# A change to a kernel

A Trainium2 kernel in raw Bass for eight cores. Each change is traced through the code before it is run; then its result is given, and at the end why.

## The reference

~~~python
import jax, jax.numpy as jnp
from jax import lax
import numpy as np
D_MODEL = 1024
BATCH = 2
SEQ = 8192
DEPTH = 1
CHUNK = 64
N_LEFT_CHUNKS = 8
BAND = (N_LEFT_CHUNKS + 1) * CHUNK
MIX_WIDTH = D_MODEL
CONV_WIDTH = MIX_WIDTH // 2
ATTN_WIDTH = MIX_WIDTH - CONV_WIDTH
HEAD_DIM = 64
N_HEADS = ATTN_WIDTH // HEAD_DIM
CONV_KERNEL = 31
MAX_REL = 128
D_FF = 2816
FFN_CONV_KERNEL = 3
IN_COLS = 2 * CONV_WIDTH + 3 * ATTN_WIDTH
EPS = 1e-6
NEG_INF = -1e30
kernel_name = "chunk_causal_conformer_hybrid_block"
def rms_norm(x, g):
    xf = x.astype(jnp.float32)
    y = xf * lax.rsqrt(jnp.mean(xf * xf, axis=-1, keepdims=True) + EPS)
    return (y * g.astype(jnp.float32)).astype(x.dtype)
def layer_norm(x, g, b):
    xf = x.astype(jnp.float32)
    mu = jnp.mean(xf, axis=-1, keepdims=True)
    xc = xf - mu
    var = jnp.mean(xc * xc, axis=-1, keepdims=True)
    y = xc * lax.rsqrt(var + EPS) * g.astype(jnp.float32) + b.astype(jnp.float32)
    return y.astype(x.dtype)
def causal_depthwise_conv(x, w, b):
    k = w.shape[0]
    c = x.shape[-1]
    y = lax.conv_general_dilated(
        x, w[:, None, :].astype(x.dtype), window_strides=(1,), padding=[(k - 1, 0)],
        dimension_numbers=("NWC", "WIO", "NWC"), feature_group_count=c)
    return y + b.astype(x.dtype)
def conformer_conv_group(a_val, a_gate, dw_w, dw_b, ln_g, ln_b):
    h = a_val * jax.nn.sigmoid(a_gate)
    h = causal_depthwise_conv(h, dw_w, dw_b)
    h = layer_norm(h, ln_g, ln_b)
    return jax.nn.silu(h)
def rel_bias_band(rel_table):
    i = np.arange(CHUNK)[:, None]
    j = np.arange(BAND)[None, :]
    rel = N_LEFT_CHUNKS * CHUNK + i - j
    idx = np.clip(rel, -MAX_REL, MAX_REL) + MAX_REL
    return rel_table[:, idx]
def chunked_band_attention(q, k, v, rel_table):
    b, t, _ = q.shape
    nc = t // CHUNK
    pad = N_LEFT_CHUNKS * CHUNK
    q = q.reshape(b, nc, CHUNK, N_HEADS, HEAD_DIM)
    def band(z):
        z = z.reshape(b, t, N_HEADS, HEAD_DIM)
        z = jnp.pad(z, ((0, 0), (pad, 0), (0, 0), (0, 0)))
        zc = z.reshape(b, nc + N_LEFT_CHUNKS, CHUNK, N_HEADS, HEAD_DIM)
        return jnp.concatenate([zc[:, s:s + nc] for s in range(N_LEFT_CHUNKS + 1)], axis=2)
    kb = band(k)
    vb = band(v)
    scale = HEAD_DIM ** -0.5
    scores = jnp.einsum("bnqhd,bnkhd->bhnqk", q, kb,
                        preferred_element_type=jnp.float32) * scale
    scores = scores + rel_bias_band(rel_table).astype(jnp.float32)[None, :, None]
    key_pos = (jnp.arange(nc)[:, None] - N_LEFT_CHUNKS) * CHUNK + jnp.arange(BAND)[None, :]
    valid = (key_pos >= 0)[None, None, :, None, :]
    scores = jnp.where(valid, scores, NEG_INF)
    p = jax.nn.softmax(scores, axis=-1)
    out = jnp.einsum("bhnqk,bnkhd->bnqhd", p.astype(vb.dtype), vb)
    return out.reshape(b, t, ATTN_WIDTH)
def conv_gated_ffn(u, w_up, dw_w, dw_b, w_down):
    h = u @ w_up
    h = causal_depthwise_conv(h, dw_w, dw_b)
    gate, val = jnp.split(h, 2, axis=-1)
    return (jax.nn.gelu(gate) * val) @ w_down
def setup_inputs(seed: int = 0) -> dict:
    key = jax.random.key(seed)
    ks = jax.random.split(key, 20)
    L = DEPTH
    nrm = jax.random.normal
    f32 = jnp.float32
    return {
        "x": nrm(ks[0], (BATCH, SEQ, D_MODEL), f32),
        "norm_mix_pre": 1.0 + 0.05 * nrm(ks[1], (L, D_MODEL), f32),
        "w_in": nrm(ks[2], (L, D_MODEL, IN_COLS), f32) * D_MODEL ** -0.5,
        "conv_dw_w": nrm(ks[3], (L, CONV_KERNEL, CONV_WIDTH), f32) * CONV_KERNEL ** -0.5,
        "conv_dw_b": 0.01 * nrm(ks[4], (L, CONV_WIDTH), f32),
        "conv_ln_g": 1.0 + 0.05 * nrm(ks[5], (L, CONV_WIDTH), f32),
        "conv_ln_b": 0.01 * nrm(ks[6], (L, CONV_WIDTH), f32),
        "rel_bias": 0.5 * nrm(ks[7], (L, N_HEADS, 2 * MAX_REL + 1), f32),
        "w_out": nrm(ks[8], (L, MIX_WIDTH, D_MODEL), f32) * MIX_WIDTH ** -0.5,
        "norm_mix_post": 1.0 + 0.05 * nrm(ks[9], (L, D_MODEL), f32),
        "norm_ffn_pre": 1.0 + 0.05 * nrm(ks[10], (L, D_MODEL), f32),
        "w_up": nrm(ks[11], (L, D_MODEL, 2 * D_FF), f32) * D_MODEL ** -0.5,
        "ffn_dw_w": nrm(ks[12], (L, FFN_CONV_KERNEL, 2 * D_FF), f32) * FFN_CONV_KERNEL ** -0.5,
        "ffn_dw_b": 0.01 * nrm(ks[13], (L, 2 * D_FF), f32),
        "w_down": nrm(ks[14], (L, D_FF, D_MODEL), f32) * D_FF ** -0.5,
        "norm_ffn_post": 1.0 + 0.05 * nrm(ks[15], (L, D_MODEL), f32),
    }
def reference(x, norm_mix_pre, w_in, conv_dw_w, conv_dw_b, conv_ln_g, conv_ln_b,
              rel_bias, w_out, norm_mix_post, norm_ffn_pre, w_up, ffn_dw_w, ffn_dw_b,
              w_down, norm_ffn_post):
    h = x
    for l in range(DEPTH):
        u = rms_norm(h, norm_mix_pre[l])
        proj = u @ w_in[l]
        a_val, a_gate, q, k, v = jnp.split(
            proj, np.cumsum([CONV_WIDTH, CONV_WIDTH, ATTN_WIDTH, ATTN_WIDTH]).tolist(), axis=-1)
        conv_out = conformer_conv_group(a_val, a_gate, conv_dw_w[l], conv_dw_b[l],
                                        conv_ln_g[l], conv_ln_b[l])
        attn_out = chunked_band_attention(q, k, v, rel_bias[l])
        mixed = jnp.concatenate([conv_out, attn_out], axis=-1) @ w_out[l]
        h = h + rms_norm(mixed, norm_mix_post[l])
        u = rms_norm(h, norm_ffn_pre[l])
        f = conv_gated_ffn(u, w_up[l], ffn_dw_w[l], ffn_dw_b[l], w_down[l])
        h = h + rms_norm(f, norm_ffn_post[l])
    return h
~~~

## The kernel

This version passes the check below. Parts that the changes do not touch are left out, as marked.

~~~python
import numpy as np
from contextlib import ExitStack
import concourse.bass as bass
import concourse.mybir as mybir
from concourse.bass_utils import run_bass_kernel_spmd
F32 = mybir.dt.float32
BF16 = mybir.dt.bfloat16
AF = mybir.ActivationFunctionType
ALU = mybir.AluOpType
D = 1024
NT = 21
NQ = 17
QC = NQ * 128
OWN = 2048
DFF = 2816
EPS = 1e-6
NB = 53200
GR = 128
FINE, FINE_END = 9216, 12288
NH = 260
NO = 257
class Sched:
    def __init__(self, nc, es):
# ... lines 24 to 27 left out
        self.sem = {e: es.enter_context(nc.semaphore("s_" + e)) for e in self.eng}
# ... lines 29 to 51 left out
        def walk(o, d):
            span = sum(s * (n - 1) for s, n in d) + esz
            full = esz
            for s, n in d:
                full *= n
            if not d or full * 2 >= span or span <= 2 * GR:
                runs.append((o, o + span))
                return
            s, n = d[0]
            for i in range(n):
                walk(o + i * s, d[1:])
# ... lines 63 to 74 left out
    def _need(self, e, tok, out):
        if tok is None:
            return
        sem, name, val, peng = tok
        if peng == "pe" and e == "pe":
            return
        if self.known[e].get(name, 0) >= val:
            return
        cur = out.get(name)
        if cur is None or cur[2] < val:
            out[name] = tok
    def _emit_waits(self, e, need):
        kn = self.known[e]
        for name, tok in need.items():
            if kn.get(name, 0) >= tok[2]:
                continue
            self.eng[e].wait_ge(tok[0], tok[2])
            kn[name] = tok[2]
            for n, v in self.snap.get((name, tok[2]), {}).items():
                if kn.get(n, 0) < v:
                    kn[n] = v
# ... lines 96 to 110 left out
    def _record(self, tok, rc, wc):
        for c in rc:
            r = self.rd.get(c)
            if r is None:
                r = self.rd[c] = {}
            cur = r.get(tok[1])
            if cur is None or cur[2] < tok[2]:
                r[tok[1]] = tok
        for c in wc:
            self.wr[c] = tok
            self.rd[c] = {}
    def _cl(self, aps):
        out = []
        for a in aps:
            out += self.cells(a)
        return out
    def op(self, e, fn, reads=(), writes=()):
        rc, wc = self._cl(reads), self._cl(writes)
        self._deps(e, rc, wc)
        ins = fn(self.eng[e])
        self.cnt[e] += 1
        ins.then_inc(self.sem[e], 1)
        tok = (self.sem[e], "s_" + e, self.cnt[e], e)
        self.snap[(tok[1], tok[2])] = dict(self.known[e])
        self._record(tok, rc, wc)
        self.ninst[e] += 1
    def mm(self, fn, reads=(), writes=(), last=True):
        e = "pe"
        rc, wc = self._cl(reads), self._cl(writes)
        self._deps(e, rc, wc)
        ins = fn(self.eng[e])
        self.ninst[e] += 1
        tok = (self.sem[e], "s_pe", self.cnt[e] + 1, e)
        if last:
            self.cnt[e] += 1
            ins.then_inc(self.sem[e], 1)
            self.snap[(tok[1], tok[2])] = dict(self.known[e])
        self._record(tok, rc, wc)
    def dma(self, q, slot, fn, reads=(), writes=()):
        if slot not in self.dsem:
            self.dsem[slot] = [self.es.enter_context(self.nc.semaphore("d_" + slot)), 0]
        rc, wc = self._cl(reads), self._cl(writes)
        self._deps(q, rc, wc, self.dlast.get(slot))
        ins = fn(self.eng[q])
        ds = self.dsem[slot]
        ins.then_inc(ds[0], 16)
        ds[1] += 16
        tok = (ds[0], "d_" + slot, ds[1], None)
        self.dlast[slot] = tok
        self.snap[(tok[1], tok[2])] = dict(self.known[q])
        self._record(tok, rc, wc)
def cat(*lists):
    out = []
    for l in lists:
        out += list(l)
    return out
def build_program():
    nc = bass.Bass("TRN2", target_bir_lowering=False)
    dr = lambda name, shape, dt=F32, kind="ExternalInput": nc.dram_tensor(name, shape, dt, kind=kind).ap()
# ... lines 170 to 184 left out
    h1s = nc.dram_tensor("h1s", [OWN, D], F32).ap()
    scr1 = nc.dram_tensor("scr1", [4, 128, 8, NH], BF16).ap()
    scr2 = nc.dram_tensor("scr2", [4, 8, 128, NO], F32).ap()
    with ExitStack() as es:
        S = Sched(nc, es)
        big = es.enter_context(nc.sbuf_tensor("big", [128, NB], F32))
        PS = es.enter_context(nc.psum_tensor("ps", [128, 8, 512], F32))
        def view(off, shape, dt):
            n = int(np.prod(shape))
            nb = n * (4 if dt == F32 else 2)
            assert off % 4 == 0 and nb % 4 == 0 and off + nb <= NB * 4, (off, nb)
            ap = big[:, off // 4:(off + nb) // 4]
            if dt != F32:
                ap = ap.bitcast(dt)
            if len(shape) == 2:
                ap = ap.rearrange("p (a b) -> p a b", a=shape[0])
            elif len(shape) == 3:
                ap = ap.rearrange("p (a b c) -> p a b c", a=shape[0], b=shape[1])
            return ap
# ... lines 204 to 206 left out
        gbA = view(1024, [1024], F32)
        gbB = view(5120, [1024], F32)
        cvt = view(9216, [40], F32)
        fdw = view(9600, [44, 4], F32)
# ... lines 211 to 215 left out
        def newstat():
            i = stat_i[0]
            stat_i[0] += 1
            assert stat_i[0] <= 448
            return stat[:, i:i + 1]
        E = view(12288, [8, 1024], BF16)
# ... lines 222 to 227 left out
        T = [view(64000 + i * 5120, [20, 16, 8], BF16) for i in range(4)]
# ... lines 229 to 235 left out
        zst = [view(108160 + i * 8320, [8 * NO], F32) for i in range(4)]
        mvr = [view(142080 + i * 1152, [NO], F32) for i in range(2)]
        cb_ring = [view(144384 + i * 1152, [2, NO], BF16) for i in range(3)]
        csq_ring = [view(147840 + i * 1152, [2, NO], BF16) for i in range(3)]
        cs2 = [view(o, [8 * NO], BF16) for o in (142080, 146304, 108160, 116480)]
        etmp = [view(o, [640], F32) for o in (101120, 103680, 60032)]
        uT = {2: view(124800, [8, 512], BF16), 1: view(132992, [8, 128], BF16), 0: view(135040, [8, 512], BF16)}
        for i in range(3):
            uT[3 + i] = view(176256 + i * 8192, [8, 512], BF16)
        W_qkv = view(151680, [8, 1536], BF16)
        wsh = view(200832, [160, 8], BF16)
        mexp = view(203392, [16, 8], BF16)
        W_glu = view(12288, [8, 1024], BF16)
        xring = [view((28672, 64000)[i // 4] + i % 4 * 4096, [1024], F32) for i in range(8)]
        ubr = [view(45056 + i * 2048, [1024], BF16) for i in range(4)]
        sigr = [view(53248 + i * 2048, [512], F32) for i in range(2)]
        junk1 = view(57344, [1024], BF16)
        wst = [view(o, [1024], F32) for o in (84480, 88576, 92672, 96768, 100864, 80384, 143232, 147328)]
        W_out = view(151680, [8, 1024], BF16)
        xt4 = [view(o, [1024], F32) for o in (172160, 176256, 168064)]
        h1r4 = [view(180352 + i * 4096, [1024], F32) for i in range(4)]
        ub4 = [view((196736, 198784, 202880)[i], [1024], BF16) for i in range(3)]
        junk4 = view(200832, [1024], BF16)
        u2T = view(12288, [8, 2052], BF16)
        W_down = view(45184, [22, 1024], BF16)
        act = view(90240, [22, 1024], BF16)
        NRING, PF = 8, 6
        wring = [view(135296 + i * 2048, [8, 128], BF16) for i in range(NRING)]
        tA = [view(151680 + i * 4224, [1026], F32) for i in range(3)]
        tB = view(176256, [1024], F32)
        xsb = [view(164352 + i * 4224, [1026], F32) for i in range(2)]
        h1f = [view(180352 + i * 4096, [1024], F32) for i in range(2)]
        ot = [view(188544 + i * 4096, [1024], F32) for i in range(2)]
        junkF = view(196736, [1024], BF16)
        edge = view(204928, [44, 2], F32)
        w_in_v = w_in_d.rearrange("(k p) c -> p k c", p=128)
        slot_of = lambda w: 12 if w == 0 else (w - 1) % 12
        psb = lambda b: PS[:, b, :]
        psb16 = lambda b: PS[:, b, :].bitcast(BF16)
        ring_i = [0]
        def nbank(n=6):
            i = ring_i[0] % n
            ring_i[0] += 1
            return i
        def rstd_from(ssq, out, n_feat, m=128):
            tmp = newstat()
            S.op("pool", lambda e: e.tensor_scalar(out=tmp[0:m, :], in0=ssq[0:m, :], scalar1=1.0 / n_feat, scalar2=EPS, op0=ALU.mult, op1=ALU.add),
                 [ssq], [tmp])
            S.op("pool", lambda e: e.tensor_tensor(out=out[0:m, :], in0=tmp[0:m, :], in1=nh1[0:m, :], op=ALU.pow), [tmp, nh1], [out])
        order = [5, 6, 7, 8, 9, 10, 11, 12, 4] + list(range(13, 21)) + [0, 1, 2, 3]
        pos = {w: i for i, w in enumerate(order)}
        grp_of = lambda w: 0 if w < 4 else (1 if w == 4 else 2 + (w - 5) // 4)
        g0_of = {0: 0, 1: 4, 2: 5, 3: 9, 4: 13, 5: 17}
        def x_dma(w, after=()):
            i = pos[w] % 8
            S.dma("sp", "xt%d" % i, lambda e: e.dma_start(out=xring[i], in_=xw[w * 128:(w + 1) * 128, :]), after, [xring[i]])
        def s1a(w):
            xt, ub = xring[pos[w] % 8], ubr[pos[w] % 4]
            ssq, r = newstat(), newstat()
            S.op("act", lambda e: e.activation(out=junk1, in_=xt, func=AF.Square, accum_out=ssq), [xt], [junk1, ssq])
            rstd_from(ssq, r, D)
            S.op("dve", lambda e: e.scalar_tensor_tensor(out=ub, in0=xt, scalar=r, in1=gbA, op0=ALU.mult, op1=ALU.mult),
                 [xt, r, gbA], [ub])
        def s1b(w):
            ub = ubr[pos[w] % 4]
            pt = psb16(6 + pos[w] % 2)
            for k in range(8):
                S.mm(lambda e, k=k: e.transpose(out=pt[:, k * 128:(k + 1) * 128], in_=ub[:, k * 128:(k + 1) * 128], identity=ident_b),
                     [ub[:, k * 128:(k + 1) * 128], ident_b], [pt], last=(k == 7))
        def s1c(w, eng="act"):
            pt = psb16(6 + pos[w] % 2)
            g = grp_of(w)
            j = w - g0_of[g]
            dst = uT[g][:, :, j * 128:(j + 1) * 128]
            if eng == "act":
                S.op("act", lambda e: e.copy(out=dst, in_=pt.rearrange("p (k t) -> p k t", k=8)), [pt], [dst])
            else:
                S.op("dve", lambda e: e.tensor_copy(out=dst, in_=pt.rearrange("p (k t) -> p k t", k=8)), [pt], [dst])
        S.op("pool", lambda e: e.memset(nh1, -0.5), [], [nh1])
        def wg_dma(k):
            S.dma("sp", "wg%d" % k, lambda e: e.dma_start(out=wst[k], in_=w_in_v[:, k, 0:1024]), [], [wst[k]])
        def wg_cast(k):
            S.op("dve", lambda e: e.tensor_copy(out=W_glu[:, k, :], in_=wst[k]), [wst[k]], [W_glu[:, k, :]])
        gcols = [((4 + c) * 128, c * 128) for c in range(4)]
        fbanks = list(range(6))
        def glu_first(ks, part):
            c0, N = ((0, 256), (256, 256), (0, 512))[part]
            for k in ks:
                for j in range(6):
                    col = gcols[j // 2][j % 2]
                    b = fbanks[j]
                    S.mm(lambda e, k=k, b=b, col=col: e.matmul(psb(b)[:, c0:c0 + N], lhsT=W_glu[:, k, col:col + 128], rhs=uT[2][:, k, c0:c0 + N],
                                                               start=(k == 0 and part == 0), stop=(k == 7), skip_group_check=True),
                         [W_glu[:, k, col:col + 128], uT[2][:, k, c0:c0 + N]], [psb(b)], last=(k == 7))
        g_row, ones = gbB[0:1, :], view(60032, [128], F32)[0:1, :]
        S.dma("act", "c_g0", lambda e: e.dma_start(out=g_row, in_=gvec_d[0:1, :]), [], [gbB])
        S.op("dve", lambda e: e.memset(ones, 1.0), [], [ones])
        for w in order[:4]:
# ... lines 334 to 341 left out
        for h_ in range(2):
            S.mm(lambda e, h_=h_: e.matmul(psb(4 + h_), lhsT=ones, rhs=g_row[:, h_ * 512:(h_ + 1) * 512], start=True, stop=True),
                 [ones, gbB], [psb(4 + h_)])
        S.op("dve", lambda e: e.tensor_copy(out=gbA.rearrange("p (a b) -> p a b", a=2), in_=PS[:, 4:6, :]), [PS[:, 4:6, :]], [gbA])
        S.op("dve", lambda e: e.tensor_copy(out=ident_b, in_=ident_f), [ident_f], [ident_b])
# ... lines 347 to 367 left out
        def adv_dma():
            if nxt[0] < len(order):
                x_dma(order[nxt[0]])
                nxt[0] += 1
        def adv_a():
            if nxt[1] < len(order):
                s1a(order[nxt[1]])
                nxt[1] += 1
        def hookfn(lim):
            def f():
                if nxt[2] < lim:
                    w = order[nxt[2]]
                    nxt[2] += 1
                    s1b(w)
                    s1c(w)
                    if lim > 8:
                        adv_a()
                        adv_dma()
                    if nxt[3] < 8:
                        k = nxt[3]
                        nxt[3] += 1
                        S.dma("pool", "wq%d" % k, lambda e: e.dma_start(out=W_qkv[:, k, :], in_=w_in_v[:, k, 1024:2560]), [], [W_qkv[:, k, :]])
            return f
        def glu(g, hook, first=False, only=None):
            lo = 96 if g == 1 else 0
            N = 32 if g == 1 else 512
# ... lines 394 to 396 left out
            def fin(c, bg, bv):
                sg = sigr[c % 2][:, :N]
                S.op("act", lambda e: e.activation(out=sg, in_=psb(bg)[:, :N], func=AF.Sigmoid), [psb(bg)], [sg])
                dst = hglu[:, c, :, n0:n0 + nn]
                S.op("dve", lambda e: e.tensor_tensor(out=dst, in0=psb(bv)[:, :N].rearrange("p (n s) -> p s n", s=8),
                                                      in1=sg.rearrange("p (n s) -> p s n", s=8), op=ALU.mult), [psb(bv), sg], [dst])
            def blk(col, b, ks):
                for k in ks:
                    S.mm(lambda e, k=k: e.matmul(psb(b)[:, :N], lhsT=W_glu[:, k, col:col + 128], rhs=rhs(k), start=(k == 0), stop=(k == 7)),
                         [W_glu[:, k, col:col + 128], rhs(k)], [psb(b)], last=(k == 7))
# ... lines 407 to 435 left out
        def build_T(cc):
            dst = T[cc % 4]
            S.op("dve", lambda e: e.tensor_tensor(out=dst, in0=wsh[:, cc * 20:(cc + 1) * 20, :].unsqueeze(2).to_broadcast([128, 20, 16, 8]),
                                                  in1=mexp.unsqueeze(1).to_broadcast([128, 20, 16, 8]), op=ALU.mult), [wsh, mexp], [dst])
# ... lines 440 to 463 left out
        def build_E(h):
            et = etmp[h % 3]
            S.op("act", lambda e: e.activation(out=E[:, h, 0:640], in_=et, func=AF.Exp), [et], [E[:, h, 0:640]])
            if h + 3 < 8:
                S.dma("pool", "eu%d" % (h % 3), lambda e: e.dma_start(out=et, in_=biasT_d[h + 3]), [], [et])
        def copy_E(h):
            S.op("dve", lambda e: e.tensor_copy(out=E[:, h, 640:1024], in_=E[:, h, 0:384]), [E[:, h, 0:384]], [E[:, h, 640:1024]])
# ... lines 471 to 478 left out
            def go():
                if eng == "act":
                    S.op("act", lambda e: e.copy(out=dst, in_=src), [src], [dst])
                else:
                    S.op("dve", lambda e: e.tensor_copy(out=dst, in_=src), [src], [dst])
# ... lines 484 to 487 left out
        def flush(age=0):
            while pend and pend[0][2] <= tick[0] - age:
                pend.pop(0)[1]()
        def proj(g, lo, N, col, bank):
            b = bank()
            for k in range(8):
                S.mm(lambda e, k=k: e.matmul(psb(b)[:, :N], lhsT=W_qkv[:, k, col:col + 128], rhs=uT[g][:, k, lo:lo + N], start=(k == 0), stop=(k == 7)),
                     [W_qkv[:, k, col:col + 128], uT[g][:, k, lo:lo + N]], [psb(b)], last=(k == 7))
            return b
        def qkv(g, bank, eng=None):
            nt = 1 if g == 1 else 4
            N = nt * 128
# ... lines 500 to 527 left out
        QL = 32
# ... lines 529 to 563 left out
        def halo_out():
            b = nbank()
            for c in range(4):
                S.mm(lambda e, c=c: e.transpose(out=psb16(b)[:, c * QL:(c + 1) * QL], in_=htok[0:QL, c * 128:(c + 1) * 128],
                                                identity=ident_b[0:QL, 0:QL]), [htok, ident_b], [psb(b)], last=(c == 3))
            dst = attn_h
            S.op("dve", lambda e: e.tensor_copy(out=dst, in_=psb16(b)[:, 0:4 * QL].rearrange("p (c t) -> p c t", c=4)), [psb(b)], [dst])
# ... lines 571 to 586 left out
        def conv_stats(u):
            for j in range(2):
                blk = 2 * u + j
                for bank, src in ((6, cb_ring[u % 3]), (7, csq_ring[u % 3])):
                    S.mm(lambda e, bank=bank, src=src, j=j: e.matmul(psb(bank)[:, :NO], lhsT=smat, rhs=src[:, j, :], start=(blk == 0), stop=(blk == 31)),
                         [smat, src[:, j, :]], [psb(bank)], last=(j == 1))
# ... lines 593 to 626 left out
        def center(q):
            z = cf[q // 2][:, 4 * (q % 2):4 * (q % 2) + 4, :]
            S.op("dve", lambda e: e.tensor_tensor(out=z, in0=z, in1=mean.unsqueeze(1).to_broadcast([128, 4, NO]), op=ALU.subtract), [z, mean], [z])
        def scale(q):
            z = cf[q // 2][:, 4 * (q % 2):4 * (q % 2) + 4, :]
            S.op("dve", lambda e: e.tensor_tensor(out=z, in0=z, in1=rstdv.unsqueeze(1).to_broadcast([128, 4, NO]), op=ALU.mult), [z, rstdv], [z])
        def z_store(cc):
            S.dma("sp", "cst%d" % cc, lambda e: e.dma_start(out=scr2[cc].rearrange("b q n -> q b n"), in_=cf[cc]),
                  [cf[cc]], [("scr2", cc)])
        def z_load(cc):
            S.dma("sp", "cld%d" % cc, lambda e: e.dma_start(out=zst[cc].rearrange("p (r n) -> p r n", r=8),
                                                            in_=scr2[cc].rearrange("b (c r) n -> (b c) r n", r=8)),
                  [("scr2", cc)], [zst[cc]])
        def silu(cc):
            for q in range(2):
                S.op("act", lambda e, q=q: e.activation(out=cs2[cc][:, 4 * NO * q:4 * NO * (q + 1)], in_=zst[cc][:, 4 * NO * q:4 * NO * (q + 1)], func=AF.Silu,
                                                        scale=cvt[:, 32 + cc:33 + cc], bias=cvt[:, 36 + cc:37 + cc]),
                     [zst[cc], cvt], [cs2[cc]])
        def reorder(cc, q):
            cv = cs2[cc].rearrange("p (r n) -> p r n", r=8)
            S.op("dve", lambda e: e.tensor_copy(out=conv_outT[:, cc, 1024 * q:1024 * (q + 1)].rearrange("p (n r) -> p n r", r=8),
                                                in_=cv[:, :, 1 + 128 * q:129 + 128 * q].rearrange("p r n -> p n r")),
                 [cs2[cc]], [conv_outT[:, cc, 1024 * q:1024 * (q + 1)]])
            if q:
                S.op("dve", lambda e: e.tensor_copy(out=conv_h[:, cc, :].unsqueeze(2), in_=cv[:, 6:8, 0:1]), [cs2[cc]], [conv_h[:, cc, :]])
        def silu_all():
            for cc in range(4):
                silu(cc)
                fill_now[0](2, "dve")
                if 1 <= cc < 3:
                    reorder(cc - 1, 0)
                    reorder(cc - 1, 1)
        hooks, late_hooks = {}, {}
        fill_now = [None]
        def at(step, f, *a, late=False):
            (late_hooks if late else hooks).setdefault(step, []).append(lambda: f(*a))
        CSTEP = [0, 1, 2, 3, 5, 6, 7, 8, 10, 11, 12, 13, 15, 16, 17, 18]
# ... lines 664 to 666 left out
        SIL = 32
        AGE = 2
# ... lines 669 to 676 left out
        def gbank():
            gen_i[0] += 1
            b = 4 + gen_i[0] % 2
            while any(x[0] == b for x in pend):
                pend.pop(0)[1]()
            return b
        PACKS = [(4, [(0, 0, 1), (5, 1, 3)]), (3, [(1, 0, 2), (6, 2, 2)]), (2, [(2, 0, 3), (7, 3, 1)]), (1, [(3, 0, 4)]), (0, [(4, 0, 4)])]
        atok = lambda h: attn_tok[:, :, h * 64:(h + 1) * 64]
        def atok_out(g, c, b=None):
            if b is None:
                b = gbank()
            for n in range(4):
                S.mm(lambda e, n=n: e.transpose(out=psb16(b)[:, n * 128:(n + 1) * 128], in_=attn_tok[:, n, c * 128:(c + 1) * 128], identity=ident_b),
                     [attn_tok[:, n, c * 128:(c + 1) * 128], ident_b], [psb(b)], last=(n == 3))
            dst = attn_outT[:, c, 512 * (g - 2):512 * (g - 1)]
            pend.append((b, lambda: S.op("dve", lambda e: e.tensor_copy(out=dst, in_=psb16(b)[:, 0:512]),
                                         [psb(b)], [dst]), tick[0]))
# ... lines 694 to 697 left out
        NS = len(steps)
        fillers = {g: qkv(g + 1, gbank) for g in (2, 3, 4)}
        cur = [2]
        def fill(n, mode=None):
            flip[1], flip[2] = mode or ("act" if cur[0] == 2 else "alt"), True
            for _ in range(n):
                next(fillers[cur[0]], None)
            flip[2] = False
        fill_now[0] = fill
        def score(si):
            g, hp, pk = steps[si]
            n0 = g0_of[g]
            e0, segs = PACKS[pk]
            pp = sp2[si % 2]
            for hh in range(2):
                p0 = hh * 64
                o_ = 0
                for x, (j, i0, ni) in enumerate(segs):
                    kk = slot_of(n0 - 4 + j) * 128
                    S.mm(lambda e, hh=hh, p0=p0, kk=kk, o_=o_, i0=i0, ni=ni, x=x: e.matmul(
                        pp[:, hh, o_:o_ + ni * 128], lhsT=kT[p0:p0 + 64, hp, kk:kk + 128], rhs=qT[g % 2][p0:p0 + 64, hp, i0 * 128:(i0 + ni) * 128],
                        start=(x == 0), stop=(x == len(segs) - 1), skip_group_check=True),
                         [kT[:, hp, kk:kk + 128], qT[g % 2][:, hp, i0 * 128:(i0 + ni) * 128]], [pp[:, hh, :]],
                         last=(hh == 1 and x == len(segs) - 1))
                    o_ += ni * 128
        def av(si):
            g, hp, pk = steps[si]
            n0 = g0_of[g]
            e0, segs = PACKS[pk]
            pT = pT_ring[si % 3]
            for hh in range(2):
                h = 2 * hp + hh
                x = 0
                for (j, i0, ni) in segs:
                    for i in range(i0, i0 + ni):
                        S.mm(lambda e, hh=hh, h=h, x=x, i=i, j=j: e.matmul(
                            obank[hh][:, i * 65:i * 65 + 65], lhsT=pT[:, hh, x * 128:(x + 1) * 128], rhs=V1[:, slot_of(n0 - 4 + j), h, :],
                            start=(pk == 0 and x == 0), stop=(pk == 4 and x == 3), skip_group_check=True),
                             [pT[:, hh, x * 128:(x + 1) * 128], V1[:, slot_of(n0 - 4 + j), h, :]], [obank[hh]], last=(x == 3))
                        x += 1
            if pk == 4:
# ... lines 739 to 742 left out
                S.op("dve", lambda e: e.tensor_tensor(out=dst.rearrange("p n (h d) -> p h n d", h=2), in0=ov[:, :, :, 0:64],
                                                      in1=rd.to_broadcast([128, 2, 4, 64]), op=ALU.mult), cat(obank, [rden]), [dst])
        def per(s):
            g, si = steps[s][0], s % 20
            if g == 2:
                return 1 if si % 2 == 0 else 0
            if g == 3:
                return 1 if si in (2, 5, 8, 11) else 0
            if g == 4:
                return 1 if si % 5 != 0 and si < 16 else 0
            return 0
        w_out_v = w_out_d.rearrange("(k p) c -> p k c", p=128)
        def load_wout():
            assert next(fillers[4], None) is None
            for k in range(8):
                S.dma("pool", "wo%d" % k, lambda e, k=k: e.dma_start(out=W_out[:, k, :], in_=w_out_v[:, k, :]), [], [W_out[:, k, :]])
            S.dma("act", "c_g2", lambda e: e.dma_start(out=gbA, in_=gvec_d[2:3, :].partition_broadcast(128)), [], [gbA])
            S.dma("act", "c_g1", lambda e: e.dma_start(out=gbB, in_=gvec_d[1:2, :].partition_broadcast(128)), [], [gbB])
        at(59, load_wout, late=True)
        score(0)
        score(1)
        fill(3)
        for s in range(NS):
            cur[0], hp, pk = steps[s]
            e0, segs = PACKS[pk]
            pp, pT = sp2[s % 2], pT_ring[s % 3]
            S.op("act", lambda e: e.activation(out=pT, in_=pp, func=AF.Exp, scale=0.125), [pp], [pT])
            S.op("dve", lambda e: e.tensor_tensor(out=pT, in0=pT, in1=E[:, 2 * hp:2 * hp + 2, e0 * 128:(e0 + 4) * 128], op=ALU.mult),
                 [pT, E[:, 2 * hp:2 * hp + 2, e0 * 128:(e0 + 4) * 128]], [pT])
            for f in hooks.pop(s, []):
# ... lines 773 to 785 left out
        av(NS - 1)
        assert not hooks and not late_hooks
        w_up_v = w_up_d.rearrange("(k p) c -> p k c", p=128)
        w_down_v = w_down_d.rearrange("(f p) c -> p f c", p=128)
        seq = [(H, j, iv) for H in range(2) for j in range(22) for iv in range(2)]
        def load_wup(si):
            H, j, iv = seq[si]
            cbk = (22 + j) if iv else j
            sl = si % NRING
            S.dma("pool", "wup%d" % sl, lambda e: e.dma_start(out=wring[sl], in_=w_up_v[:, :, cbk * 128:(cbk + 1) * 128]), [], [wring[sl]])
        pair = lambda i: 2 * ((i + 1) % 3)
        rows = lambda i: 128 if i else 2
        def a4_s0(i):
            xt, m = xt4[i % 3], rows(i)
            src_x = xw[640 + 128 * (i - 1):640 + 128 * i, :] if i else xw[638:640, :]
            S.dma("sp", "xu%d" % (i % 3), lambda e: e.dma_start(out=xt[0:m, :], in_=src_x), [], [xt])
            for half in range(2):
                bk = pair(i) + half
                for k in range(8):
                    if i:
                        src = (conv_outT if k < 4 else attn_outT)[:, k % 4, 128 * (i - 1):128 * i]
                    else:
                        src = conv_h[:, k, :] if k < 4 else attn_h[:, k - 4, QL - 2:QL]
                    S.mm(lambda e, k=k, half=half, src=src, bk=bk: e.matmul(psb(bk)[0:m, :], lhsT=src, rhs=W_out[:, k, half * 512:(half + 1) * 512],
                                                                            start=(k == 0), stop=(k == 7)),
                         [src, W_out[:, k, half * 512:(half + 1) * 512]], [psb(bk)], last=(k == 7))
        def a4_s1(i):
            m = rows(i)
            pp = PS[0:m, pair(i):pair(i) + 2, :]
            xt, h1 = xt4[i % 3][0:m, :], h1r4[i % 4][0:m, :]
            ssq, r = newstat(), newstat()
            S.op("act", lambda e: e.activation(out=junk4[0:m, :].rearrange("p (a b) -> p a b", a=2), in_=pp, func=AF.Square, accum_out=ssq[0:m, :]),
                 [pp], [junk4, ssq])
            rstd_from(ssq, r, D, m)
            for half in range(2):
                hs = slice(half * 512, (half + 1) * 512)
                S.op("dve", lambda e, half=half, hs=hs: e.scalar_tensor_tensor(out=h1[:, hs], in0=pp[:, half, :], scalar=r[0:m, :], in1=gbB[0:m, hs],
                                                                               op0=ALU.mult, op1=ALU.mult), [psb(pair(i) + half), r, gbB[:, hs]], [h1[:, hs]])
            S.op("dve", lambda e: e.tensor_tensor(out=h1, in0=h1, in1=xt, op=ALU.add), [h1, xt], [h1])
        def a4_s2(i):
            m = rows(i)
            h1, ub = h1r4[i % 4][0:m, :], ub4[i % 3][0:m, :]
            if i >= 1:
                S.dma("sp", "h1w%d" % (i % 4), lambda e: e.dma_start(out=h1s[(i - 1) * 128:i * 128, :], in_=h1), [h1], [("h1s", i - 1)])
            ssq, r = newstat(), newstat()
            S.op("act", lambda e: e.activation(out=junk4[0:m, :], in_=h1, func=AF.Square, accum_out=ssq[0:m, :]), [h1], [junk4, ssq])
            rstd_from(ssq, r, D, m)
            S.op("dve", lambda e: e.scalar_tensor_tensor(out=ub, in0=h1, scalar=r[0:m, :], in1=gbA[0:m, :], op0=ALU.mult, op1=ALU.mult), [h1, r, gbA], [ub])
        def a4_s2b(i):
            m = rows(i)
            ub = ub4[i % 3][0:m, :]
            pt = psb16(6 + i % 2)
            for k in range(8):
                S.mm(lambda e, k=k: e.transpose(out=pt[:, k * 128:k * 128 + m], in_=ub[:, k * 128:(k + 1) * 128], identity=ident_b[0:m, 0:m]),
                     [ub, ident_b], [pt], last=(k == 7))
        def a4_s3(i):
            pt = psb16(6 + i % 2)
            ptv = pt.rearrange("p (k t) -> p k t", k=8)
            if i >= 1:
                dst = u2T[:, :, 2 + 128 * (i - 1):2 + 128 * i]
                S.op("act", lambda e: e.copy(out=dst, in_=ptv), [pt], [("u2", i)])
            else:
                S.op("act", lambda e: e.activation(out=u2T[:, :, 0:2], in_=ptv[:, :, 0:2], func=AF.Identity, scale=flag), [pt, flag], [u2T, ("u2", 0)])
        def a4_iter(t):
            if 0 <= t - 6 < NQ:
                a4_s3(t - 6)
            if 0 <= t - 5 < NQ:
                a4_s2b(t - 5)
            if 0 <= t - 3 < NQ:
                a4_s2(t - 3)
            if 0 <= t - 1 < NQ - 1:
                a4_s1(t - 1)
            if t < NQ:
                a4_s0(t)
        for t in range(NQ):
            if t == 2:
                atok_out(5, 3, 7)
                flush()
            a4_iter(t)
            if t == 8:
                for si in range(PF):
                    load_wup(si)
        tailq = list(range(NQ, NQ + 6))
        PU = [PS[:, 3 * i:3 * i + 3, :] for i in range(2)]
        PU2 = [PS[:, 2 * i:2 * i + 2, :] for i in range(3)]
        PD = PS[:, 6:8, :]
        def emit_wdown(H):
            for i in range(8):
                tile = H * 8 + i
                pd3 = PD if i % 2 == 0 else PU2[1]
                pdv = pd3.rearrange("p a b -> p (a b)")
                order_ = [(half, f) for f in range(22) for half in range(2)] if i == 0 else [(half, f) for half in range(2) for f in range(22)]
                for half, f in order_:
                    lt = act[:, f, i * 128:(i + 1) * 128]
                    rh = W_down[:, f, half * 512:(half + 1) * 512]
                    S.mm(lambda e, lt=lt, rh=rh, half=half, f=f: e.matmul(pd3[:, half, :], lhsT=lt, rhs=rh, start=(f == 0), stop=(f == 21)),
                         [lt, rh], [pd3[:, half, :]], last=(f == 21))
                hr, oo = h1f[tile % 2], ot[tile % 2]
                S.dma("sp", "h1r%d" % (tile % 2), lambda e: e.dma_start(out=hr, in_=h1s[tile * 128:(tile + 1) * 128, :]), [("h1s", tile)], [hr])
                if tile == 15:
                    emit_last(pd3, hr, oo)
                    continue
                ssq, r = newstat(), newstat()
                S.op("act", lambda e: e.activation(out=junkF, in_=pdv, func=AF.Square, accum_out=ssq), [pd3], [junkF, ssq])
                rstd_from(ssq, r, D)
                S.op("dve", lambda e: e.scalar_tensor_tensor(out=oo, in0=pdv, scalar=r, in1=gbB, op0=ALU.mult, op1=ALU.mult), [pd3, r, gbB], [oo])
                S.op("dve", lambda e: e.tensor_tensor(out=oo, in0=oo, in1=hr, op=ALU.add), [oo, hr], [oo])
                S.dma("sp", "ow%d" % (tile % 2), lambda e: e.dma_start(out=out_d[tile * 128:(tile + 1) * 128, :], in_=oo), [oo], [("out", tile)])
        def emit_last(pd3, hr, oo):
            cs_ = [newstat(), newstat()]
            t0, t1, r = newstat(), newstat(), newstat()
            hs = [slice(0, 512), slice(512, 1024)]
            for h_ in range(2):
                S.op("act", lambda e, h_=h_: e.activation(out=junkF[:, hs[h_]], in_=pd3[:, h_, :], func=AF.Square, accum_out=cs_[h_]),
                     [pd3[:, h_, :]], [junkF[:, hs[h_]], cs_[h_]])
                S.op("dve", lambda e, h_=h_: e.tensor_tensor(out=oo[:, hs[h_]], in0=pd3[:, h_, :], in1=gbB[:, hs[h_]], op=ALU.mult),
                     [pd3[:, h_, :], gbB[:, hs[h_]]], [oo[:, hs[h_]]])
            S.op("pool", lambda e: e.tensor_scalar(out=t0, in0=cs_[0], scalar1=1.0 / D, scalar2=EPS, op0=ALU.mult, op1=ALU.add), [cs_[0]], [t0])
            S.op("dve", lambda e: e.tensor_scalar(out=t1, in0=cs_[1], scalar1=1.0 / D, scalar2=t0, op0=ALU.mult, op1=ALU.add), [cs_[1], t0], [t1])
            S.op("pool", lambda e: e.tensor_tensor(out=r, in0=t1, in1=nh1, op=ALU.pow), [t1, nh1], [r])
            for h_ in range(2):
                S.op("dve", lambda e, h_=h_: e.scalar_tensor_tensor(out=oo[:, hs[h_]], in0=oo[:, hs[h_]], scalar=r, in1=hr[:, hs[h_]],
                                                                    op0=ALU.mult, op1=ALU.add), [oo[:, hs[h_]], r, hr[:, hs[h_]]], [oo[:, hs[h_]]])
                S.dma(("sp", "act")[h_], "owl%d" % h_, lambda e, h_=h_: e.dma_start(out=out_d[15 * 128:16 * 128, hs[h_]], in_=oo[:, hs[h_]]),
                      [oo[:, hs[h_]]], [("outl", h_)])
        u2keys = [[("u2", i) for i in range(9)], [("u2", i) for i in range(8, 17)]]
        pending = [None]
        for si, (H, j, iv) in enumerate(seq):
            if si + PF < len(seq):
                load_wup(si + PF)
            if 2 <= si < 24:
                f = si - 2
                S.dma("pool", "wd%d" % f, lambda e, f=f: e.dma_start(out=W_down[:, f, :], in_=w_down_v[:, f, :]), [], [W_down[:, f, :]])
            if si == 10:
                S.dma("act", "c_g3", lambda e: e.dma_start(out=gbB, in_=gvec_d[3:4, :].partition_broadcast(128)), [], [gbB])
            b0 = 1024 * H
            cbk = (22 + j) if iv else j
            wr = wring[si % NRING]
            if H == 0:
                pu, nv, m0, mw = PU[si % 2], 3, 0, 342
            else:
                pu, nv, m0, mw = PU2[(0, 2, 1)[(si - 44) % 3]], 2, 2, 512
            kv = [(k, v) for v in range(nv) for k in range(8)] if si < 2 else [(k, v) for k in range(8) for v in range(nv)]
            for k, v in kv:
                c0 = b0 + m0 + mw * v
                rh = u2T[:, k, c0:c0 + mw]
                S.mm(lambda e, k=k, v=v, rh=rh: e.matmul(pu[:, v, 0:mw], lhsT=wr[:, k, :], rhs=rh, start=(k == 0), stop=(k == 7)),
                     [wr[:, k, :]] + u2keys[H], [pu[:, v, :]], last=(k == 7 and v == nv - 1))
            if si == 0:
                a4_s1(NQ - 1)
            ta, xs = tA[si % 3], xsb[si % 2]
            p3 = lambda ap: ap[:, m0:1026].rearrange("p (v m) -> p v m", v=nv)
            S.op("act", lambda e: e.copy(out=p3(xs), in_=pu[:, :, 0:mw]), [pu], [xs[:, m0:1026]])
            if H == 0:
                S.op("pool", lambda e: e.tensor_copy(out=edge[:, cbk, :], in_=xs[:, 1024:1026]), [xs], [edge])
            else:
                S.op("pool", lambda e: e.tensor_copy(out=xs[:, 0:2], in_=edge[:, cbk, :]), [edge], [xs[:, 0:2]])
            S.op("act", lambda e: e.activation(out=p3(ta), in_=pu[:, :, 0:mw], func=AF.Identity, scale=fdw[:, cbk, 2:3], bias=fdw[:, cbk, 3:4]),
                 [pu, fdw], [ta])
            S.op("dve", lambda e: e.scalar_tensor_tensor(out=tB, in0=xs[:, 1:1025], scalar=fdw[:, cbk, 1:2], in1=ta[:, 2:1026], op0=ALU.mult, op1=ALU.add),
                 [xs, fdw, ta], [tB])
            S.op("dve", lambda e: e.scalar_tensor_tensor(out=ta[:, 2:1026], in0=xs[:, 0:1024], scalar=fdw[:, cbk, 0:1], in1=tB, op0=ALU.mult, op1=ALU.add),
                 [xs, fdw, tB], [ta])
            av_ = act[:, j, :]
            if tailq and si % 2 == 0:
                a4_iter(tailq.pop(0))
            if pending[0] is not None:
                pending[0]()
            if not iv:
                pending[0] = lambda av_=av_, ta=ta: S.op("act", lambda e: e.activation(out=av_, in_=ta[:, 2:1026], func=AF.Gelu_apprx_tanh), [ta], [av_])
            else:
                pending[0] = lambda av_=av_, ta=ta: S.op("dve", lambda e: e.tensor_tensor(out=av_, in0=av_, in1=ta[:, 2:1026], op=ALU.mult), [av_, ta], [av_])
            if j == 21 and iv:
                pending[0]()
                pending[0] = None
# ... lines 961 to 966 left out
_CACHE = {}
# ... lines 968 to 998 left out
def kernel(**inputs):
# ... lines 1000 to 1002 left out
    for c in range(8):
# ... lines 1004 to 1011 left out
        in_maps.append(m)
    if "nc" not in _CACHE:
        _CACHE["nc"] = build_program()
    nc, dbg = _CACHE["nc"]
# ... lines 1016 to 1023 left out
~~~

## The check

Each version is built for the chip and then run in the instruction-level simulator with its race detector on. The run must end, and the outputs must be finite and agree with the reference within bounds. A version can fail by a data race, a semaphore race, a deadlock, NaN or inf, wrong values, a read of memory that it has not written, or a refusal by the build. The simulator fills memory that was never written with NaN and refuses most reads of bytes that still belong to an earlier tile. The race detector takes semaphore waits and drains, with what follows from them, as order. Queue order serves between TensorE's matmuls and transposes, except in the row-tile case below; on another engine it does not order a compute instruction's write after an earlier compute instruction's read, whatever the distance. It also counts as data races, when nothing orders them, two engines on one PSUM bank and 32-partition quadrant, reads included; two matmuls from different row tiles of one tiling mode into one bank and quadrant; and two Pool instructions in which different Q7 cores both read or both write the same 16 partitions, the cores being counted from each operand's start partition. A wait on an engine's compute instruction covers its earlier compute instructions. Most reads of SBUF or PSUM bytes last written under another tensor's name are refused, padding included.

## Change 1, to the kernel above

~~~diff
--- before.py
+++ after.py
@@ -809,27 +809,34 @@
                     S.mm(lambda e, k=k, half=half, src=src, bk=bk: e.matmul(psb(bk)[0:m, :], lhsT=src, rhs=W_out[:, k, half * 512:(half + 1) * 512],
                                                                             start=(k == 0), stop=(k == 7)),
                          [src, W_out[:, k, half * 512:(half + 1) * 512]], [psb(bk)], last=(k == 7))
+        rr = {}
         def a4_s1(i):
             m = rows(i)
             pp = PS[0:m, pair(i):pair(i) + 2, :]
-            xt, h1 = xt4[i % 3][0:m, :], h1r4[i % 4][0:m, :]
+            h1 = h1r4[i % 4][0:m, :]
             ssq, r = newstat(), newstat()
             S.op("act", lambda e: e.activation(out=junk4[0:m, :].rearrange("p (a b) -> p a b", a=2), in_=pp, func=AF.Square, accum_out=ssq[0:m, :]),
                  [pp], [junk4, ssq])
             rstd_from(ssq, r, D, m)
-            for half in range(2):
-                hs = slice(half * 512, (half + 1) * 512)
-                S.op("dve", lambda e, half=half, hs=hs: e.scalar_tensor_tensor(out=h1[:, hs], in0=pp[:, half, :], scalar=r[0:m, :], in1=gbB[0:m, hs],
-                                                                               op0=ALU.mult, op1=ALU.mult), [psb(pair(i) + half), r, gbB[:, hs]], [h1[:, hs]])
-            S.op("dve", lambda e: e.tensor_tensor(out=h1, in0=h1, in1=xt, op=ALU.add), [h1, xt], [h1])
-        def a4_s2(i):
+            S.op("dve", lambda e: e.tensor_tensor(out=h1.rearrange("p (a b) -> p a b", a=2), in0=pp, in1=gbB[0:m, :].rearrange("p (a b) -> p a b", a=2),
+                                                  op=ALU.mult), [pp, gbB], [h1])
+            rr[i] = r
+        def a4_s1b(i):
             m = rows(i)
-            h1, ub = h1r4[i % 4][0:m, :], ub4[i % 3][0:m, :]
+            xt, h1, r = xt4[i % 3][0:m, :], h1r4[i % 4][0:m, :], rr[i]
+            S.op("dve", lambda e: e.scalar_tensor_tensor(out=h1, in0=h1, scalar=r[0:m, :], in1=xt, op0=ALU.mult, op1=ALU.add), [h1, xt, r], [h1])
             if i >= 1:
                 S.dma("sp", "h1w%d" % (i % 4), lambda e: e.dma_start(out=h1s[(i - 1) * 128:i * 128, :], in_=h1), [h1], [("h1s", i - 1)])
+        def a4_sq(i):
+            m = rows(i)
+            h1 = h1r4[i % 4][0:m, :]
             ssq, r = newstat(), newstat()
             S.op("act", lambda e: e.activation(out=junk4[0:m, :], in_=h1, func=AF.Square, accum_out=ssq[0:m, :]), [h1], [junk4, ssq])
             rstd_from(ssq, r, D, m)
+            rr[i] = r
+        def a4_s2(i):
+            m = rows(i)
+            h1, ub, r = h1r4[i % 4][0:m, :], ub4[i % 3][0:m, :], rr[i]
             S.op("dve", lambda e: e.scalar_tensor_tensor(out=ub, in0=h1, scalar=r[0:m, :], in1=gbA[0:m, :], op0=ALU.mult, op1=ALU.mult), [h1, r, gbA], [ub])
         def a4_s2b(i):
             m = rows(i)
@@ -847,16 +854,9 @@
             else:
                 S.op("act", lambda e: e.activation(out=u2T[:, :, 0:2], in_=ptv[:, :, 0:2], func=AF.Identity, scale=flag), [pt, flag], [u2T, ("u2", 0)])
         def a4_iter(t):
-            if 0 <= t - 6 < NQ:
-                a4_s3(t - 6)
-            if 0 <= t - 5 < NQ:
-                a4_s2b(t - 5)
-            if 0 <= t - 3 < NQ:
-                a4_s2(t - 3)
-            if 0 <= t - 1 < NQ - 1:
-                a4_s1(t - 1)
-            if t < NQ:
-                a4_s0(t)
+            for lag, f in ((7, a4_s3), (6, a4_s2b), (1, a4_s1), (2, a4_s1b), (3, a4_sq), (4, a4_s2), (0, a4_s0)):
+                if 0 <= t - lag < NQ and not (t >= NQ and lag == 1):
+                    f(t - lag)
         for t in range(NQ):
             if t == 2:
                 atok_out(5, 3, 7)
@@ -865,7 +865,7 @@
             if t == 8:
                 for si in range(PF):
                     load_wup(si)
-        tailq = list(range(NQ, NQ + 6))
+        tailq = list(range(NQ, NQ + 7))
         PU = [PS[:, 3 * i:3 * i + 3, :] for i in range(2)]
         PU2 = [PS[:, 2 * i:2 * i + 2, :] for i in range(3)]
         PD = PS[:, 6:8, :]
@@ -913,8 +913,9 @@
         for si, (H, j, iv) in enumerate(seq):
             if si + PF < len(seq):
                 load_wup(si + PF)
-            if 2 <= si < 24:
-                f = si - 2
+            for f in range(22):
+                if 2 + f * 36 // 22 != si:
+                    continue
                 S.dma("pool", "wd%d" % f, lambda e, f=f: e.dma_start(out=W_down[:, f, :], in_=w_down_v[:, f, :]), [], [W_down[:, f, :]])
             if si == 10:
                 S.dma("act", "c_g3", lambda e: e.dma_start(out=gbB, in_=gvec_d[3:4, :].partition_broadcast(128)), [], [gbB])
~~~

### Trace

1. The hunks, in order.
 - `rr = {}`: a Python dict that carries the stat column of each tile from stage to stage.
 - `a4_s1`: two half-bank `scalar_tensor_tensor` ops and the add of `xt` become one `tensor_tensor` of `pp` (two PSUM banks) with `gbB` into `h1`. It no longer reads `r` or `xt`.
 - `a4_s1b`: new; `h1 = h1*r + xt` on DVE, then the `h1w` store.
 - `a4_sq` and `a4_s2`: the former `a4_s2` split into square plus rstd, and the scaling into `ub`.
 - `a4_iter`: lags become s3 7, s2b 6, s1 1, s1b 2, sq 3, s2 4, s0 0, run in the listed order; s1 is skipped for `t >= NQ`.
 - `tailq`: 17..23 instead of 17..22.
 - W_down loads: issued at `si = 2 + f*36//22`, no longer 2..23.

2. New operands. `pp` is `[m,2,512]` fp32 in PSUM, `gbB` viewed the same way lies in SBUF, and the output is SBUF. The Trainium skill's PSUM page permits one VectorE tensor input from PSUM, which is what this has. `a4_s1b` has two SBUF tensor inputs, `h1` and `xt`, both starting at partition 0, so in the same quadrant. Row count m is 2 for i=0 and 128 otherwise, the same for all operands. These are legal.

3. Does the DVE multiply collide with the ACT Square on the same banks? Formerly the DVE ops read `r`, which came through Pool from `ssq`, so they followed the Square. Now the multiply lists only `[pp, gbB]` and `[h1]`. The skill's PSUM page says that two engines reading one bank and quadrant collide. Whether `_deps` orders reader against reader in PSUM is in left-out lines. The printed evidence is `emit_last`: ACT Square reads `pd3[:, h_, :]`, and the DVE multiply reads the same bank with only `[pd3[:, h_, :], gbB[...]]` listed and writes `oo`, which shares nothing with the Square's outputs. No printed operand orders those two, yet that version is clean under a detector that counts such reads. That points to `_deps` ordering PSUM readers across engines. Some doubt stays open, small.

4. `rr` by hand. Tile 0: s1 at t=1 sets `rr[0]`, s1b at t=2 reads it, sq at t=3 replaces it, s2 at t=4 reads the new one. Tile 16: s1 is called by `if si == 0: a4_s1(NQ - 1)`, before `a4_iter(17)`; s1b is at t=18, sq at 19, s2 at 20, s2b at 22, s3 at 23. `tailq` reaches 23, so all stages run. Stat use per tile is still four `newstat` plus two temporaries, unchanged.

5. Ring `h1r4`, four slots. Tile i is first written at t=i+1 and last read by s2 at t=i+4; slot reuse by s1(i+4) comes at t=i+5. For tile 16, slot 0: s2(12) runs at t=16, before si=0. Its `h1w` store is tracked through `[h1]`. Nothing is overwritten early.

6. Ring `ub4`, three slots, and banks 6 and 7. `ub(i)` is written at t=i+4 and read at t=i+6; s2(i+3) comes at t=i+7. s3(i) at t=i+7 precedes s2b(i+2) at t=i+8 on the same bank. Banks 6 and 7 are outside `PU` (0..5) during H=0, and the tail ends at si=12, long before `PD` is used at si=43.

7. u2T readiness. Before si=0 the loop has done s3 for tiles 0..9 (16-7=9). H=0 reads columns 0..1025, that is tiles 0..8. H=1 starts at si=44, with s3(16) at si=12. The producers are all earlier.

8. W_down. f=0 gives si=2, f=11 gives 20, f=21 gives 2+34=36; each f occurs once. `emit_wdown` follows H=0, and each read of `W_down[:, f, ...]` is tracked. `gbB` is reloaded at si=10, after the last s1 at si=0. These close.

9. Ring `xt4` inside the loop. s0(i) loads slot i%3 at t=i; s1b(i) reads it at t=i+2; s0(i+3) reloads at t=i+3. So within t<17 the three slots suffice. But the last reads now lie in the FFN loop, where other views use the same bytes. What holds those bytes then?

10. Addresses: `xt4` is at 172160, 176256 and 168064, 4096 bytes each. `tB = view(176256, [1024], F32)` is exactly `xt4[1]`, bytes 176256..180352. `xsb[0]` is 164352..168456 and `xsb[1]` 168576..172680. Tile 15 uses `xt4[0]` (172160..176256) and tile 16 uses `xt4[1]`, since 16%3=1.

11. Tile 15: s1b(15) runs in `a4_iter(17)` at si=0. By then si=0 has written `xsb[0]`, `tA[0]` and `tB`; none touches 172160..176256. `xsb[1]`, which reaches 172680, is first written at si=1. Tile 15 is intact.

12. Tile 16: formerly `a4_s1(16)` at si=0 read `xt` right after the first matmuls, before the `scalar_tensor_tensor(out=tB, ...)` of that trip. Now s1b(16) runs in `a4_iter(18)`, popped at si=2. By then `tB` has been written at si=0, si=1 and si=2, the last just before `a4_iter`. Does a reload intervene? The only `xu1` load for tile 16 is s0(16) at t=16. So `a4_s1b(16)` adds the depthwise partial sum for cbk=1 instead of x.

13. Does a dependency repair that? `S` orders instructions in program order by cells: the si=0 `tB` write waits for the DMA and then replaces the data; s1b waits for the DVE writer. Order is respected, so no race arises; the content is simply wrong. `xt4[1]` and `tB` are views of one tensor, `big`, so no foreign-name refusal follows. `tB` was fully written with finite values, so NaN does not arise from it.

14. Consequence: h1 tile 15 (rows 1920..2047 of each core) has lost its residual x and holds an unrelated sum of comparable size. It is stored to `h1s`, normalised into u2T and added into the output. One sixteenth of the rows are wrong by order one.

15. Weighing: the overwrite of `xt4[1]` by `tB` is certain on every schedule. The only competitor met earlier is the PSUM read pair of step 3, which `emit_last` argues against. The forecast is a run that ends with finite, wrong outputs.

Verdict before the run: it gives wrong values (chance of passing: 3 in 100).

### Result

The version gave wrong values.

~~~text
output 0 (2, 8192, 1024): relative error 2.442e-01 (under 2e-2 is asked for); farthest at (1, 2018, 681): 4.537746906280518 for -5.448890209197998
~~~

## Trying a fix

Step 12 found it: `tB` overwrites `xt4[1]` before `a4_s1b(16)`. Row 2018 of batch 1 lies in rows 1920..2047 of its core, in that tile; 2.442e-01 is its footprint. Tile 15 holds by step 11, so only tile 16's residual add must precede the `tB` writes.

~~~diff
--- before.py
+++ after.py
@@ -856,5 +856,5 @@
         def a4_iter(t):
             for lag, f in ((7, a4_s3), (6, a4_s2b), (1, a4_s1), (2, a4_s1b), (3, a4_sq), (4, a4_s2), (0, a4_s0)):
-                if 0 <= t - lag < NQ and not (t >= NQ and lag == 1):
+                if 0 <= t - lag < NQ and not (t - lag == NQ - 1 and lag in (1, 2)):
                     f(t - lag)
         for t in range(NQ):
@@ -935,4 +935,5 @@
             if si == 0:
                 a4_s1(NQ - 1)
+                a4_s1b(NQ - 1)
             ta, xs = tA[si % 3], xsb[si % 2]
             p3 = lambda ap: ap[:, m0:1026].rearrange("p (v m) -> p v m", v=nv)
~~~

At `si == 0` the add for tile 16 now follows its multiply and precedes the first `tB` write, so it reads x. `a4_iter(17)` still adds tile 15, and `a4_iter(18)` no longer repeats tile 16. `rr[16]` is read before `a4_sq` replaces it, and no buffer or stat column is added. The small remaining risk is a milder numeric fault that the large error hid. Chance of passing: 95 in 100.

The patched version passed the check.

The pass confirms the cause: order came from the program, and reading x before the first `tB` write mends the values; the patched version was not run on a chip. The patch cures the fault. On the DVE queue it also puts the `tB` write of si=0 behind the add for tile 16, which waits for that tile's `r`, as the DVE ops of `a4_s1(NQ - 1)` did before the change. It gives up the extra trips between the multiply and add for tile 16 alone, whose add and `h1w` store move to si=0. Giving `tB` bytes free at that time would also do.

## Why change 1 failed

The rule comes from the code: waits that follow program order keep the order of accesses, not the contents of reused bytes. A read moved behind another write of its bytes waits for that write and takes its data.

Before the change, `a4_s1(NQ - 1)` read `xt` ahead of the first `tB` write, which protected these lines.

A chip would be harmed too (not run): correctly ordered instructions compute the wrong sum.

The trace in hindsight. The forecast of wrong values was right. Steps 10 and 12 decided it, and they hold: equal byte ranges, then the read at si=2 after three `tB` writes.

Recounted: the `tB`, `xt4` and `xsb` ranges, lags, `tailq` trips (si=0 to 12), W_down steps (2, 20, 36), u2T columns and stat counts all agree. One word of step 1 is false: the old `scalar_tensor_tensor` ops were not half-bank, since each read `pp[:, half, :]`, 512 fp32 values, a whole bank and half of the pair. Nothing later rests on that word.

Step 3 rested on left-out `_deps` lines and an inference from `emit_last`. The patched version keeps the same Square and multiply on the same banks, so its pass settles that doubt for the checker; a chip was not run. Step 13's ordering also leaned on `_deps`; the report of wrong values, with no race, supports it. No second fault was named, and the pass showed none.

To carry over. When a software-pipelined stage is delayed past a phase boundary, compare the byte range of every buffer it still reads with the views that the next phase writes before the new, later read.
